# A change to a kernel

A Trainium2 kernel in raw Bass. Each change is traced through the code before it is run; then its result is given, and at the end why.

## The inputs

From the reference program:

~~~python
D_MODEL = 1024
BATCH = 1
SEQ = 1024
DEPTH = 1
MIX_WIDTH = D_MODEL
RWKV_WIDTH = MIX_WIDTH // 2
RWKV_HEAD_DIM = 64
RWKV_HEADS = RWKV_WIDTH // RWKV_HEAD_DIM
RWKV_DECAY_LORA = 64
RWKV_AAA_LORA = 64
RWKV_GATE_LORA = 128
RWKV_GN_EPS = 64e-5
GLA_WIDTH = MIX_WIDTH - RWKV_WIDTH
GLA_HEADS = 4
GLA_DV = GLA_WIDTH // GLA_HEADS
GLA_DK = GLA_DV // 2
GLA_KEY_WIDTH = GLA_HEADS * GLA_DK
GLA_GATE_LORA = 16
GLA_GATE_TEMP = 16.0
GLA_CHUNK = 64
CONV_WIDTH = 3
PLE_DIM = 256
D_FF = -(-8 * D_MODEL // (3 * 256)) * 256
NORM_EPS = 1e-6
RWKV_SPLITS = (RWKV_WIDTH, 2 * RWKV_WIDTH, 3 * RWKV_WIDTH,
               3 * RWKV_WIDTH + 2 * RWKV_DECAY_LORA,
               3 * RWKV_WIDTH + 2 * RWKV_DECAY_LORA + RWKV_AAA_LORA)
RWKV_IN_WIDTH = RWKV_SPLITS[-1] + RWKV_GATE_LORA
GLA_SPLITS = (2 * GLA_KEY_WIDTH + GLA_WIDTH, 2 * GLA_KEY_WIDTH + 2 * GLA_WIDTH)
GLA_IN_WIDTH = GLA_SPLITS[-1] + 2 * GLA_GATE_LORA
IN_WIDTH = RWKV_IN_WIDTH + GLA_IN_WIDTH
GRID_W = 64
def setup_inputs(seed=0):
    out = dict(first_inputs(seed))
    for name, value in second_inputs(seed + 1).items():
        if name != "x":
            out[name + "_2"] = value
    return out
def setup_inputs(seed=0):
    import zlib
    import numpy as np
    out = dict(_drawn_inputs(seed))
    spreads = {}
    factors = {'rwkv_ln_b': 5.857,
     'gla_a_up': 3.0,
     'ple_gate_b': 8.0,
     'ctx_2': 6.264,
     'c_ctx_2': 3.003,
     'b_ada_2': 3.407,
     'norm1_g_2': 8.0,
     'norm2_g_2': 22.074,
     'dw_bias_2': 36.919,
     'conv_ln_g_2': 51.803,
     'conv_ln_b_2': 47.371,
     'rpb_2': 25.1,
     'final_g_2': 21.769}
    for name, (base, spread) in spreads.items():
        noise = np.random.default_rng([zlib.crc32(name.encode()), seed]).standard_normal(out[name].shape)
        drawn = base * np.exp(spread * noise) if base else spread * noise
        out[name] = __import__('jax').numpy.asarray(drawn.astype(out[name].dtype))
    for name, factor in factors.items():
        out[name] = (out[name] * factor).astype(out[name].dtype)
    return out
~~~

## The kernel

This version passes the check below. Parts that the changes do not touch are left out, as marked.

~~~python
import math
from contextlib import ExitStack
import numpy as np
import concourse.bass as bass
from concourse import mybir
F32 = mybir.dt.float32
F32R = mybir.dt.float32r
ALU = mybir.AluOpType
ACTF = mybir.ActivationFunctionType
AX = mybir.AxisListType
PART = 128
TOK = 1024
HALF = 512
D = 1024
DC = D // PART
CH = 64
NBLK = TOK // PART
RW = 512
RPAIR = 4
LANES = 2 * RPAIR
# ... lines 21 to 27 stand in the diff
CTX = 256
HEADS = 8
GRID = 64
ROWS = TOK // GRID
WIN_R, WIN_C = 8, 16
RPB_R, RPB_C = 2 * WIN_R - 1, 2 * WIN_C - 1
# ... lines 34 to 37 left out
def constants():
    c = {}
    f = np.float32
    c["ident"] = np.eye(PART, dtype=f)
    t = np.arange(PART)
    same = (t[:, None] // CH) == (t[None, :] // CH)
    tri = np.zeros((2, PART, 2, PART), f)
    s, q = t[:, None], t[None, :]
    for d, (inc, exc) in enumerate((((s <= q), (s < q)), ((s >= q), (s > q)))):
# ... lines 47 to 66 stand in the diff
    m[:, 1, 0] = tt[:, None] > tt[None, :]
# ... lines 68 to 85 stand in the diff
    c["head_ones"] = hb.astype(f)
    c["head_sel"] = np.stack([t < CH, t >= CH], 1).astype(f)
    n = 16
    inv = (np.float32(10000.0) ** (-np.arange(n, dtype=f) / n)).astype(f)
    tok = np.arange(TOK)
    ch = np.arange(64)
    p = np.where((ch < 32)[:, None], (tok // GRID)[None, :], (tok % GRID)[None, :]).astype(f)
    ang = (p * inv[ch % n][:, None]).astype(f)
    sign = np.where((ch % 32) < 16, -1.0, 1.0).astype(f)[:, None]
    c["rope_cos"] = np.tile(np.cos(ang), (2, 1)).astype(f)
    c["rope_sin"] = np.tile(np.sin(ang) * sign, (2, 1)).astype(f)
    c["swap"] = (s == (q ^ 16)).astype(f)
    cs = np.clip(np.arange(GRID) - WIN_C // 2, 0, GRID - WIN_C)
    inside = (np.arange(GRID)[None, :] >= cs[:, None]) & (np.arange(GRID)[None, :] < cs[:, None] + WIN_C)
    c["col_mask"] = np.tile(np.where(inside, 0.0, NEG).astype(f), (2, 1))
    return c
class Count:
    real = False
    def __init__(self, nc, name, step):
        self.sem, self.step, self.n, self.at = nc.alloc_semaphore(name), step, 0, {}
    def one(self, *name):
        self.n += 1
        if name:
            self.at[name] = self.n
        return self.sem, self.step
# ... lines 111 to 123 left out
    def wait_ge(self, *marks):
        for counter, n in marks:
            if counter.real and n > self.seen.get(counter, 0):
                self.seen[counter] = n
                self.e.wait_ge(counter.sem, n * counter.step)
# ... lines 129 to 136 left out
def blk(n):
    return slice(n * PART, (n + 1) * PART)
def rep(ap, n):
    return ap.unsqueeze(1).to_broadcast([ap.shape[0], n] + list(ap.shape[1:]))
def rep_mid(ap, n):
    return ap.unsqueeze(2).to_broadcast([ap.shape[0], ap.shape[1], n, ap.shape[2]])
def rep_last(ap, n):
    return ap.to_broadcast([ap.shape[0], ap.shape[1], n])
H01 = [slice(0, 64), slice(64, 128)]
class Columns:
    def __init__(self):
        self.rows, self.at, self.n = [], {}, 0
    def add(self, name, ap2d):
        self.at[name] = self.n
        r = 0
        while r < ap2d.shape[0]:
            k = min(ap2d.shape[0] - r, PART - self.n % PART)
            self.rows.append((self.n, k, ap2d[r:r + k, :]))
            self.n += k
            r += k
class Kernel:
    def __init__(self, nc, ins, out):
# ... lines 159 to 161 left out
        self.act = self.engine("act", nc.scalar)
        self.dve = self.engine("dve", nc.vector)
        self.pool = self.engine("pool", nc.gpsimd)
        self.sp = self.engine("sp", nc.sync)
        self.engines = (self.pe, self.act, self.dve, self.pool, self.sp)
        self.t_misc, self.t_h, self.t_st, self.t_in = (self.transfer(n) for n in ("t_misc", "t_h", "t_st", "t_in"))
# ... lines 168 to 173 stand in the diff
        self.t_d = [self.transfer(f"t_d{n}") for n in range(2)]
        self.t_out = [self.transfer(f"t_out{n}") for n in range(2)]
        self.ps = nc.alloc_psum_tensor("ps", [PART, 8, HALF], F32)
        self.room, self.made, self.also = 0, 0, {}
        self.dram = {}
        for n, shape in (("h", (NBLK, PART, D)), ("rows", (4, D)), ("la", (NBLK, PART, 512)), ("sg", (2, NBLK + 1, PART, RW)), ("lo", (3, PART, TOK)),
                         ("nd", (2, LANES, PART, CH)), ("zd", (2, 8, 4, 2, 2, 16, 16)), ("v", (PART, 4, TOK)), ("y_gla", (PART, 4, TOK)),
                         ("rpb", (HEADS, RPB_R, GRID, PART))):
            self.dram[n] = nc.dram_tensor(f"{n}_dram", shape, F32, kind="Internal").ap()
# ... lines 183 to 186 left out
    def transfer(self, name):
        t = Count(self.nc, name, 16)
        self.counters.append(t)
        return t
    def sb(self, name, shape, dt=F32):
        n = 4
        for s in shape[1:]:
            n *= s
        self.made += 1
        t = self.nc.alloc_sbuf_tensor_at(f"{name}_{self.made}", shape, dt, offset=self.base + self.room)
        self.room += -(-n // 32) * 32
        assert self.base + self.room <= self.nc.sbuf_usable_end, (name, self.room)
        return t
# ... lines 200 to 204 left out
    def col(self, name, k=0, rows=PART):
        at = self.cols_at[name] + k
# ... lines 207 to 225 left out
        i, sb = self.i, self.sb
# ... lines 227 to 242 left out
        self.columns, self.cols_at, self.nt = c, c.at, -(-c.n // PART)
        self.base = -(-self.nc.sbuf_base // 32) * 32
        self.cols = sb("cols", [PART, self.nt * PART])
        self.ident, self.ones = sb("ident", [PART, PART]), sb("ones", [PART, PART])
# ... lines 247 to 250 left out
        self.rows = sb("rows", [PART, self.nt, PART])
        self.room = self.r0 = r0
        self.plan_block1()
        self.plan_tail()
    def plan_block1(self):
        sb = self.sb
        r0 = self.room
        self.room = self.nc.sbuf_usable_end // 32 * 32 - self.base - 20 * TOK
        self.aw, self.a_x, self.a_c = [sb("aw", [PART, HALF]) for k in range(4)], [sb("a_x", [PART, HALF]) for k in range(2)], [sb("a_c", [PART, HALF]) for k in range(2)]
        self.a_t = [sb("a_t", [PART, HALF]) for k in range(2)]
        self.room = r0
# ... lines 262 to 265 left out
        r2 = self.room
        self.room = r0
        self.B = sb("B1", [PART, DC, TOK])
        self.A = sb("A1", [PART, DC, TOK])
        self.room = r2
        self.g_qkv, self.g_gate = sb("g_qkv", [PART, 8, TOK]), sb("g_gate", [PART, 4, TOK])
        r3 = self.room
# ... lines 273 to 277 left out
        r5 = self.room
        self.g_la = sb("g_la", [PART, NBLK, 512])
        self.room = r3 - 4 * TOK * 4
        self.g_lb = sb("g_lb", [PART, NBLK, 512])
        self.room = r3 - 4 * TOK * 4
        self.x_w = [sb("x_w", [PART, DC, PART]) for k in range(2)]
# ... lines 284 to 296 stand in the diff
        self.room = r3 + 64 * TOK - 4 * TOK
        self.g_tmp = sb("g_tmp", [PART, 2, TOK])
        self.room = r2
        self.rkv = sb("r_rkv", [PART, 12, TOK])
        r4 = self.room
# ... lines 302 to 306 left out
        self.room = r4
# ... lines 308 to 313 left out
        self.room = r4
        self.tri, self.gram_mask = sb("tri", [PART, 2, 2 * PART]), sb("gram_mask", [PART, 2, 2, CH])
        self.lev_mask, self.eye, self.eye16 = sb("lev_mask", [PART, 2, 2, CH]), sb("eye", [PART, CH]), sb("eye16", [32, 2, 16, 16])
# ... lines 317 to 320 left out
        self.XT, self.S = ([sb(n, [PART, LANES, CH]) for k in range(2)] for n in ("s_XT", "s_S"))
        self.T, self.Rn, self.U = (sb(n, [PART, LANES, CH]) for n in ("s_T", "s_Rn", "s_U"))
        self.N16, self.Z16, self.tmp16 = sb("s_N16", [32, 2, 16, 16]), sb("s_Z16", [32, 2, 2, 16, 16]), sb("s_tmp16", [32, 128])
        self.F, self.last = [sb("s_F", [PART, LANES, 1]) for k in range(3)], sb("s_last", [PART, LANES, 1])
        self.room = r0 + 4 * TOK * 4
        self.NM, self.BK = [sb("s_NM", [PART, LANES, 2, CH]) for k in range(3)], sb("s_BK", [PART, LANES, 2, CH])
        self.room = r2 + 8 * TOK * 4
        self.VT = sb("s_VT", [PART, NSUB, 4, CH])
        self.room = r4
# ... lines 330 to 334 left out
        self.room = self.r0 + int(1024 * kb)
        return self.sb(name, shape, dt)
    def plan_tail(self):
        put, wide, rows = self.put, [PART, DC, TOK], [PART, NBLK, D]
        hf, row = [PART, DC, HALF], [PART, D]
        self.o_w, self.o_wh, self.ys = put(32, "o_w", [PART, DC, D]), put(140, "o_wh", [PART, DC, D], F32R), put(172, "ys_h", wide, F32R)
        self.o_wl, self.ys_l = put(32, "o_wl", [PART, DC, D], F32R), put(0, "ys_l", wide, F32R)
        self.H = put(64, "H", rows)
# ... lines 343 to 367 left out
        self.sc, self.P, self.PT = ([put(at + 3 * k, n, [PART, 768]) for k in range(2)] for n, at in (("sc", 0), ("P", 6), ("PT", 184)))
# ... lines 369 to 466 left out
        sp, w = self.sp, blocks[j]
# ... lines 468 to 488 left out
        pe, ps, begun = self.pe, self.ps, set()
# ... lines 490 to 515 left out
    def rsqrt_dve(self, tag, n, sums, op0, c0, op1=None, c1=None, src=None, dst=None):
# ... lines 517 to 547 left out
        sp = self.sp
        sp.e.dma_start(self.ident[:], self.i["k_ident"]).then_inc(*self.t_misc.one("ident"))
        sp.wait_ge(self.dve["zeroed"])
        for at, k, src in self.columns.rows:
# ... lines 552 to 590 left out
    def load_x_dve(self):
        dve, at = self.dve, self.cols_at["norm_mix_pre"]
# ... lines 593 to 607 left out
    def gla_in_sp(self):
        sp, i, blocks = self.sp, self.i, self.gla_blocks()
# ... lines 610 to 616 left out
        for d in range(2):
            sp.e.dma_start(self.g_aup[16 * d:16 * d + 16, 256 * d:256 * d + 256], i["gla_a_up"][0, d]).then_inc(*self.t_misc.one())
            sp.e.dma_start(self.g_ab[:, 256 * d:256 * d + 256], i["gla_a_b"][0, d:d + 1, :].to_broadcast([PART, 256])) \
                .then_inc(*self.t_misc.one("g_ab"))
# ... lines 621 to 627 left out
        sp.e.dma_start(self.dram["rpb"].rearrange("h r q c -> (h r) q c"), rep(self.rp[:], GRID)).then_inc(*self.t_h.one("rpb"))
        for j in range(7, 13):
            self.split_load_sp("g", self.w, blocks, j)
        sp.wait_ge(self.dve["la", 1])
        sp.e.dma_start(self.dram["la"].rearrange("n p c -> p n c"), self.g_la[:]).then_inc(*self.t_misc.one("la"))
        self.meet(sp, "gla_in", self.t_misc["la"], self.t_h["rpb"])
    def gla_in_pe(self):
        pe, blocks = self.pe, self.gla_blocks()
        def decays(t):
            pe.wait_ge(self.dve["alo"], self.t_misc["g_ab"], self.act["x_inv"])
# ... lines 638 to 641 left out
        after = {(j, 1): (lambda t=j - 2: decays(t)) for j in range(2, 6)}
        after[0, 1] = lambda: self.over_pe("x", NBLK, self.x_w[0][:].rearrange("p a b -> p (a b)"))
# ... lines 644 to 649 left out
    def gla_in_act(self):
        act, at, blocks = self.act, self.cols_at, self.gla_blocks()
        act.e.activation(self.cc[:, :, 0], self.cols[:, at["c_2"]:at["c_2"] + DC], ACTF.Silu).then_inc(*act.one())
        act.e.activation(self.cc[:, :, 1], self.cols[:, at["c_ctx"]:at["c_ctx"] + DC], ACTF.Silu).then_inc(*act.one("cc"))
# ... lines 654 to 660 left out
        act.e.activation(two(self.g_inv[:]), self.ps[:, 6:8, :], ACTF.Copy).then_inc(*act.one("x_inv"))
        act.wait_ge(act["cc"])
        hs = (slice(0, NBLK // 2), slice(NBLK // 2, NBLK))
        for j in range(13):
# ... lines 665 to 667 left out
            if 2 <= j < 10:
                act.wait_ge(self.dve["g_cv", j - 1])
                act.e.activation(self.g_qkv[:, j - 2, :], self.g_cv[(j - 1) % 2][:], ACTF.Silu).then_inc(*act.one("g_s", j - 1))
# ... lines 671 to 673 left out
            if j == 4:
                act.c.activation(self.g_qkv[:, 0:2, :], self.g_qkv[:, 0:2, :], ACTF.Copy, scale=CH ** -0.5).then_inc(*act.one())
            if j == 7:
                for n, h in enumerate(hs):
                    act.wait_ge(self.dve["lb", n])
                    act.e.activation(self.g_lb[:, h], self.g_lb[:, h], ACTF.Exp).then_inc(*act.one("lb", n))
# ... lines 680 to 686 left out
    def gla_in_dve(self):
        dve, blocks = self.dve, self.gla_blocks()
        la, lb = self.g_la, self.g_lb
# ... lines 690 to 701 left out
        for j in range(13):
            rows = 32 if j == 0 else PART
# ... lines 704 to 710 left out
            dve.c.tensor_tensor(two(to), self.bank2(j, rows), two(self.g_inv[0:rows]), ALU.mult).then_inc(*dve.one("g_read", j))
# ... lines 712 to 719 left out
            else:
                dve.at["g_cv", j] = dve.n
            for t in (2 * j - 4, 2 * j - 3) if 2 <= j < 6 else ():
                dve.wait_ge(self.pe["g_la", t], self.t_misc["g_ab"])
                dve.c.tensor_tensor(la[:, t], self.ps[:, 6 + t % 2, :], self.g_ab[:], ALU.add).then_inc(*dve.one("la0", t))
                dve.c.scalar_tensor_tensor(out=lb[:, t], in0=la[:, t], scalar=-1.0, in1=la[:, t], op0=ALU.mult, op1=ALU.min) \
                    .then_inc(*dve.one("lb", t // 4))
                dve.c.tensor_scalar(la[:, t], la[:, t], 0.0, None, ALU.min).then_inc(*dve.one())
            if j == 8:
                for n in range(2):
                    h = slice(4 * n, 4 * n + 4)
                    dve.wait_ge(self.act["ln", n])
                    dve.c.tensor_tensor(la[:, h], la[:, h], lb[:, h], ALU.subtract).then_inc(*dve.one("la", n))
            if j in (7, 8, 11):
                self.ada_bias_dve((7, 8, 11).index(j))
# ... lines 735 to 886 stand in the diff
        for h in range(4):
            pe.wait_ge(self.act["go_sq", h])
            self.token_sums_pe(self.g_tmp[:, h % 2, :], self.ones[:, 0:2], 16 * h, NBLK, "go_sums", h)
        for h in range(4):
            if h:
# ... lines 892 to 894 left out
    def gla_out_act(self):
        act = self.act
        for h in range(4):
            if h >= 2:
                act.wait_ge(self.pe["go_sums", h - 2])
            act.e.activation(self.g_tmp[:, h % 2, :], self.g_o[:, h, :], ACTF.Square).then_inc(*act.one("go_sq", h))
# ... lines 901 to 927 left out
    def rwkv_in_sp(self):
        sp, blocks = self.sp, self.rwkv_blocks()
# ... lines 930 to 932 left out
        sp.e.dma_start(self.dram["y_gla"], self.g_o[:]).then_inc(*self.t_keep.one("y_gla"))
# ... lines 934 to 936 left out
        sp.e.dma_start(self.dram["lo"][0], self.r_wlo[:]).then_inc(*self.t_st.one())
        sp.e.dma_start(self.dram["lo"][1, 0:CH], self.r_alo[:]).then_inc(*self.t_st.one())
        sp.e.dma_start(self.dram["lo"][2], self.r_sglo[:]).then_inc(*self.t_st.one("lo"))
# ... lines 940 to 944 left out
        after = {(j, 1): (lambda g=g: self.ada_sum_pe(g)) for g, j in zip(range(4, 11), (3, 5, 6, 8, 10, 11, 13))}
        after[0, 1] = lambda: self.over_pe("xr", NBLK, self.r_sh[1][:])
# ... lines 947 to 949 left out
    def rwkv_in_act(self):
        act, blocks = self.act, self.rwkv_blocks()
        act.wait_ge(self.pe["xr", "over"])
        act.e.activation(two(self.r_inv[:]), self.ps[:, 6:8, :], ACTF.Copy).then_inc(*act.one("xr_inv"))
# ... lines 954 to 967 left out
    def rwkv_in_dve(self):
# ... lines 969 to 974 left out
        for j in range(15):
            dst, mu, rows = self.rwkv_dst(j)
# ... lines 977 to 980 left out
            dve.c.tensor_tensor(two(z[0:rows, 1:TOK + 1]), self.bank2(j, rows), two(self.r_inv[0:rows]), ALU.mult).then_inc(*dve.one("r_read", j))
            dve.c.tensor_tensor(s[0:rows], z[0:rows, 0:TOK], z[0:rows, 2:TOK + 2], ALU.add).then_inc(*dve.one())
# ... lines 983 to 991 left out
    def rwkv_prep_sp(self):
        sp, i, sg = self.sp, self.i, self.dram["sg"]
        sp.e.dma_start(self.dram["v"], self.rkv[:, 8:12, :]).then_inc(*self.t_keep.one("v"))
        sp.wait_ge(self.dve["mod_rows"])
        sp.e.dma_start(self.dram["rows"].rearrange("r (c p) -> c r p", p=PART), self.mod_rows[:].rearrange("c (r p) -> c r p", p=PART)) \
            .then_inc(*self.t_b[0].one("rows"))
        for dst, src in ((self.r_wlo2[:], self.dram["lo"][0]), (self.r_alo2[:], self.dram["lo"][1, 0:CH]), (self.r_hsel[:], i["k_head_sel"]),
                         (self.r_aup[:], i["rwkv_a_up"][0])):
            sp.e.dma_start(dst, src).then_inc(*self.t_misc.one())
        sp.wait_ge(self.dve["wup0"])
        for d in range(2):
            sp.e.dma_start(self.r_wup[CH * d:CH * d + CH, d, :], i["rwkv_w_up"][0, d]).then_inc(*self.t_misc.one())
# ... lines 1004 to 1012 left out
        pe, ps = self.pe, self.ps
# ... lines 1014 to 1080 left out
        sp, i, sg, pe, dve = self.sp, self.i, self.dram["sg"], self.pe, self.dve
# ... lines 1082 to 1110 left out
    def hb(self, d, b, at=0):
# ... lines 1112 to 1130 left out
    def rwkv_scan_pe(self):
        pe, act, dve, ps = self.pe, self.act, self.dve, self.ps
# ... lines 1133 to 1141 left out
        for u in range(-2, NSUB):
            n, m = u + 2, u + 1
            if u >= 0:
                tok = [w[0] // CH for w in self.gla_where(u // 2, u % 2)]
                S, XT, AR, BKT, MM, NM = self.S[u % 2], self.XT[u % 2], self.AR[u % 3], self.BKT[u % 3], self.MM[u % 3], self.NM[u % 3]
# ... lines 1147 to 1222 left out
    def rwkv_scan_act(self):
        pe, act, dve, ps = self.pe, self.act, self.dve, self.ps
        L = [slice(0, 4), slice(4, 8)]
# ... lines 1226 to 1261 left out
    def substitute_dve(self, n):
# ... lines 1263 to 1267 left out
        N, Z = self.N16[:, 0], self.Z16[:, 0, 1]
        def both(x, second, first, rest):
            return bass.AP(tensor=x.tensor, offset=x.offset + first, ap=[x.ap[0], [second - first, 2]] + rest)
        for s in range(15):
# ... lines 1272 to 1274 left out
            rows = both(Z, zn + (q + 1) * 16, p, [[16, k], [1, s + 1]])
# ... lines 1276 to 1280 left out
    def rwkv_scan_dve(self):
        pe, act, dve, ps = self.pe, self.act, self.dve, self.ps
        L = [slice(0, 4), slice(4, 8)]
# ... lines 1284 to 1288 left out
        def products(n):
            t, AR, F = n // 2, self.AR[n % 3], self.F[n % 3]
            where = self.gla_where(t, n % 2)
            for d in range(2):
                tok, s = where[d]
                tc, W = slice(s * CH, (s + 1) * CH), slice(tok, tok + CH)
                last = s * CH + (CH - 1 if d == 0 else 0)
# ... lines 1296 to 1305 left out
                dve.c.tensor_copy(self.last[:, L[d]], self.Ei[:, L[d], last:last + 1]).then_inc(*dve.one("pr", n, d))
        products(0)
        for u in range(-2, NSUB):
# ... lines 1309 to 1315 left out
            if u >= 0:
                S, Sn = self.S[u % 2], self.S[(u + 1) % 2]
                for d in range(2):
                    dve.wait_ge(pe["ss", u, d])
                    dve.e.tensor_tensor(Sn[:, L[d]], S[:, L[d]], self.hb(d, 3), ALU.add).then_inc(*dve.one("S", u, d))
# ... lines 1321 to 1328 left out
            if u >= 0:
                for d in range(2):
                    tok = self.gla_where(u // 2, u % 2)[d][0]
                    yv = self.B[:, 0:4, tok:tok + CH]
# ... lines 1333 to 1351 left out
        sp, i = self.sp, self.i
# ... lines 1353 to 1366 left out
    def low_in_place(self, eng, low, x, high, *name):
        eng.e.tensor_tensor(low, x, high.bitcast(F32), ALU.subtract).then_inc(*eng.one(*name))
# ... lines 1369 to 1434 left out
        pe, act, dve, ps = self.pe, self.act, self.dve, self.ps
# ... lines 1436 to 1470 left out
        act.e.activation(junk, x, ACTF.Square, accum_out=self.st[:, 0, c]).then_inc(*act.one(tag, "sq", t))
# ... lines 1472 to 1509 left out
        sp, i = self.sp, self.i
# ... lines 1511 to 1577 left out
    def mlp_sp(self, tag, f, nblk, ups, down, first, rows=lambda: None):
        sp, pe = self.sp, self.pe
# ... lines 1580 to 1599 left out
    def part_act(self, high, x, *name):
        self.act.e.activation(high, x, ACTF.Copy).then_inc(*self.act.one(*name))
    def part_dve(self, low, x, high, *name):
        self.dve.e.tensor_tensor(low, x, high.bitcast(F32), ALU.subtract).then_inc(*self.dve.one(*name))
    def mlp_pe(self, tag, f, nblk, nb, x, read, turn, ready, between=lambda: None):
        pe, act, dve, ps = self.pe, self.act, self.dve, self.ps
# ... lines 1606 to 1660 left out
        last = downs(nblk - 1)
# ... lines 1662 to 1700 left out
    def mlp_dve(self, tag, f, nblk, finish, hidden, add, early, tail=lambda t: None):
# ... lines 1702 to 1760 left out
        sp, i, pe = self.sp, self.i, self.pe
# ... lines 1762 to 1962 left out
    def ada_gain_dve(self):
        dve, at = self.dve, self.cols_at
        for k, (g, sc, who) in enumerate((("norm1_g_2", 8, 0), ("norm1_g_2", 8, 1), ("norm2_g_2", 32, 0))):
# ... lines 1966 to 1972 left out
        sp, i, pe, act, dve = self.sp, self.i, self.pe, self.act, self.dve
# ... lines 1974 to 2020 left out
        pe, ps, act, dve = self.pe, self.ps, self.act, self.dve
# ... lines 2022 to 2024 left out
        after = {(j, 0): (lambda j=j: self.context_product_pe(j)) for j in range(12, 20)}
        after[0, 0] = lambda: self.hx_turn_pe(NBLK - 2)
        after[1, 0] = lambda: self.hx_turn_pe(NBLK - 1)
        after[1, 1] = self.context_pe
# ... lines 2029 to 2111 left out
        act, pe, dve, ps = self.act, self.pe, self.dve, self.ps
# ... lines 2113 to 2182 left out
        sp = self.sp
# ... lines 2184 to 2186 left out
    def attention_pe(self):
        pe, act, dve, ps = self.pe, self.act, self.dve, self.ps
# ... lines 2189 to 2207 left out
        def values(t, u):
            pr, rs = u % 4, self.windows(t)[u // 4][0]
# ... lines 2210 to 2239 left out
    def attention_act(self):
        pe, act, dve, ps = self.pe, self.act, self.dve, self.ps
# ... lines 2242 to 2262 left out
        def folded(t, n):
            act.wait_ge(pe["fold", t, n])
            tok = (2 * t + n) * GRID
            act.e.activation(self.Ya[:, :, tok:tok + GRID], ps[:, 7, 256 * n:256 * n + 256].rearrange("p (u c) -> p u c", u=4), ACTF.Copy) \
                .then_inc(*act.one("Y", t, n))
        for t in range(NBLK):
            for n in range(2):
                tok = (2 * t + n) * GRID
# ... lines 2271 to 2286 left out
    def attention_dve(self):
        pe, act, dve, ps = self.pe, self.act, self.dve, self.ps
# ... lines 2289 to 2291 left out
        for pr in range(4):
# ... lines 2293 to 2321 left out
        for t in range(NBLK):
            for n in range(2):
                tok = (2 * t + n) * GRID
# ... lines 2325 to 2338 left out
        sp, i = self.sp, self.i
# ... lines 2340 to 2368 left out
        dve, bank = self.dve, self.hn_bank(t)
# ... lines 2370 to 2435 left out
    def mlp2_sp(self):
        w1, w2 = self.i["w_mlp1_2"][0], self.i["w_mlp2_2"][0]
        def rows():
# ... lines 2439 to 2487 left out
        sp, out = self.sp, self.out.rearrange("b (n p) c -> n p (b c)", p=PART)
# ... lines 2489 to 2510 left out
~~~

## The check

Each version is built for the chip and then run in the instruction-level simulator with its race detector on. The run must end, and the outputs must be finite and agree with the reference within bounds. A version can fail by a data race, a semaphore race, a deadlock, NaN or inf, wrong values, a read of memory that it has not written, or a refusal by the build. The simulator fills memory that was never written with NaN and refuses most reads of bytes that still belong to an earlier tile.

## Change 1, to the kernel above

~~~diff
--- before.py
+++ after.py
@@ -21,7 +21,7 @@
 LEVELS = 6
 NSUB = 16
 GPAIR = 2
-GLEV = LEVELS + 1
+GLEV = LEVELS
 GSLOT = GLEV + 2
 DFF = 2816
 DFF2 = 4096
@@ -47,20 +47,22 @@
         tri[d, :, 0] = DECAY * np.where(same, inc.astype(f) - 0.5, 0)
         tri[d, :, 1] = DECAY * np.where(same, exc.astype(f) - 0.5, 0)
     c["tri"] = np.ascontiguousarray(tri.transpose(1, 0, 2, 3)).reshape(PART, -1)
-    g = np.zeros((2, PART, GSLOT, PART), f)
+    tt = np.arange(CH)
+    g, gm = np.zeros((2, CH, GSLOT, CH), f), np.zeros((2, CH, GLEV * CH + 1), f)
     for d in range(2):
-        pos = (t % CH) if d == 0 else (CH - 1 - t % CH)
+        pos = tt if d == 0 else CH - 1 - tt
         ps, pq = pos[:, None], pos[None, :]
-        for lev in range(1, GLEV):
-            w = 2 ** (lev - 1)
+        for lev in range(GLEV):
+            w = 2 ** lev
             mid = (pq // (2 * w)) * 2 * w + w
-            m = np.where(pq >= mid, (ps >= mid) & (ps <= pq), (ps > pq) & (ps < mid))
-            g[d, :, lev] = m & same
-        g[d, :, GLEV] = (ps <= pq) & same
-        g[d, :, GLEV + 1] = (ps > pq) & same
+            g[d, :, lev] = np.where(pq >= mid, (ps >= mid) & (ps <= pq), (ps > pq) & (ps < mid))
+            gm[d, :, lev * CH:(lev + 1) * CH] = (ps // (2 * w) == pq // (2 * w)) & (ps < mid) & ((pq >= mid) | ((ps == pq) & (pq == mid - 1)))
+        g[d, :, GLEV] = ps <= pq
+        g[d, :, GLEV + 1] = ps > pq
+        gm[d, :, GLEV * CH] = pos == CH - 1
     g /= 16.0
-    c["gsum"] = np.ascontiguousarray(g.transpose(1, 0, 2, 3)).reshape(PART, -1)
-    tt = np.arange(CH)
+    c["gsum"] = np.tile(g.transpose(1, 0, 2, 3).reshape(CH, -1), (2, 1))
+    c["gla_mask"] = np.tile(gm.transpose(1, 0, 2).reshape(CH, -1), (2, 1))
     m = np.zeros((CH, 2, 2, CH), f)
     m[:, 0, 0] = tt[:, None] < tt[None, :]
     m[:, 0, 1] = tt[:, None] <= tt[None, :]
@@ -68,18 +70,14 @@
     m[:, 1, 1] = tt[:, None] >= tt[None, :]
     c["gram_mask"] = np.tile(m.reshape(CH, -1), (2, 1))
     lm = np.zeros((CH, LEVELS, 2, CH), f)
-    gm = np.zeros((CH, 2, GLEV, CH), f)
     for d in range(2):
         pos = tt if d == 0 else CH - 1 - tt
-        gm[:, d, 0] = np.eye(CH)
         for lev in range(LEVELS):
             w = 2 ** lev
             blk = pos // (2 * w)
             late = (pos % (2 * w)) >= w
             lm[:, lev, d] = (blk[:, None] == blk[None, :]) & late[:, None] & ~late[None, :]
-            gm[:, d, lev + 1] = (blk[:, None] == blk[None, :]) & ~late[:, None] & late[None, :]
     c["lev_mask"] = np.tile(lm.reshape(CH, -1), (2, 1))
-    c["gla_mask"] = np.tile(gm.reshape(CH, -1), (2, 1))
     c["eye16"] = np.tile(np.eye(16, dtype=f).reshape(1, 1, 256), (32, 2, 1)).reshape(32, 512)
     c["stack_eye"] = np.tile(np.eye(CH, dtype=f), (2, 1))
     hb = (t[:, None] // CH) == (t[None, :] // CH)
@@ -168,6 +166,7 @@
         self.t_n, self.t_z, self.t_keep = (self.transfer(n) for n in ("t_n", "t_z", "t_keep"))
         self.t_k, self.t_r = ([self.transfer(f"{n}{k}") for k in range(8)] for n in ("t_k", "t_r"))
         self.t_b = [self.transfer(f"t_b{k}") for k in range(4)]
+        self.t_lat = [self.transfer(f"t_lat{k}") for k in range(2)]
         self.t_x = [self.transfer(f"t_x{k}") for k in range(3)]
         self.t_a = [self.transfer(f"t_a{k}") for k in range(4)]
         self.t_w = [self.transfer(f"t_w{n}") for n in range(2)]
@@ -284,13 +283,25 @@
         self.room = r5
         self.x_row = [sb("x_row", [PART, D]) for k in range(3)]
         self.room = r3
-        self.gsum, self.gmask = sb("gsum", [PART, 2, GSLOT, PART]), sb("gmask", [PART, 2, GLEV, CH])
-        self.g_lat, self.g_E = sb("g_lat", [PART, 2, 256]), sb("g_E", [PART, 4, GSLOT, PART])
-        self.g_Qs, self.g_Qe = sb("g_Qs", [PART, 4, GLEV, CH]), sb("g_Qe", [PART, 4, PART])
-        self.g_Kb = sb("g_Kb", [PART, 4, GLEV + 1, PART])
-        self.g_VT, self.g_KeT, self.g_VP = (sb(n, [PART, 4, PART]) for n in ("g_VT", "g_KeT", "g_VP"))
-        self.g_SM, self.g_Pc = sb("g_SM", [PART, 4, GLEV, CH]), sb("g_Pc", [PART, 4, CH])
-        self.g_Pb, self.g_S = sb("g_Pb", [PART, 4, PART]), sb("g_S", [PART, 4, PART])
+        self.g_VT = sb("g_VT", [PART, NSUB, 2, PART])
+        self.g_Qs, self.g_Kb = ([sb(n, [PART, 4, GLEV, CH]) for k in range(2)] for n in ("g_Qs", "g_Kb"))
+        r6 = self.room
+        self.g_SM = [sb("g_SM", [PART, 2, GLEV * CH + 1]) for d in range(2)]
+        self.g_qe = [sb("g_qe", [PART, 4, CH]) for k in range(3)]
+        self.g_ke, self.g_KeT, self.g_P = ([sb(n, [PART, 4, CH]) for k in range(2)] for n in ("g_ke", "g_KeT", "g_P"))
+        self.g_S = [sb("g_S", [PART, 4, PART]) for k in range(2)]
+        self.gsum, self.gmask, self.g_eye = sb("gsum", [PART, 2, GSLOT * CH], F32R), sb("gmask", [PART, 2, GLEV * CH + 1]), sb("g_eye", [PART, CH])
+        r7 = self.room
+        self.g_lat = [sb("g_lat", [PART, 2, 256]) for k in range(2)]
+        self.g_lah = [sb("g_lah", [PART, 2, 256], F32R) for k in range(2)]
+        self.g_last = [sb("g_last", [PART, 4, 1]) for k in range(3)]
+        self.room = r7
+        self.g_lal = [sb("g_lal", [PART, 2, 256], F32R) for k in range(2)]
+        self.room = r6
+        self.gsum_raw = sb("gsum_raw", [PART, 2 * GSLOT * CH])
+        self.room = r2 + 4 * 4 * TOK
+        self.g_E = [sb("g_E", [PART, 4, GSLOT, CH]) for k in range(2)]
+        self.room = r3 + 75 * TOK + TOK // 2
         self.g_o = sb("g_o", [PART, 4, TOK])
         self.room = r3 + 17 * TOK * 4 + 256
         self.rp = sb("b_rp", [HEADS * RPB_R, PART])
@@ -735,152 +746,191 @@
         self.ada_bias_dve(3)
         self.meet(dve, "gla_in")
     def gla_scan_sp(self):
-        sp, i = self.sp, self.i
-        sp.e.dma_start(self.gsum[:].rearrange("p a b c -> p (a b c)"), i["k_gsum"]).then_inc(*self.t_misc.one())
-        sp.e.dma_start(self.gmask[:].rearrange("p a b c -> p (a b c)"), i["k_gla_mask"]).then_inc(*self.t_misc.one("gmask"))
+        sp, i, la = self.sp, self.i, self.dram["la"]
+        sp.e.dma_start(self.g_eye[:], i["k_stack_eye"]).then_inc(*self.t_misc.one())
+        sp.e.dma_start(self.gsum_raw[:], i["k_gsum"]).then_inc(*self.t_misc.one())
+        sp.e.dma_start(self.gmask[:].rearrange("p a c -> p (a c)"), i["k_gla_mask"]).then_inc(*self.t_misc.one("gmask"))
         for t in range(NBLK):
-            if t:
-                sp.wait_ge(self.pe["gs", t - 1, 1, 1])
-            sp.e.dma_start(self.g_lat[:, 0, :], self.dram["la"][t, :, 0:256]).then_inc(*self.t_in.one())
-            sp.e.dma_start(self.g_lat[:, 1, :], self.dram["la"][7 - t, :, 256:512]).then_inc(*self.t_in.one("lat", t))
+            if t >= 2:
+                sp.wait_ge(self.pe["g_sum", 2 * t - 3, 1, 1])
+            sp.e.dma_start(self.g_lat[t % 2][:, 0, :], la[t, :, 0:256]).then_inc(*self.t_lat[t % 2].one())
+            sp.e.dma_start(self.g_lat[t % 2][:, 1, :], la[NBLK - 1 - t, :, 256:512]).then_inc(*self.t_lat[t % 2].one("lat", t))
         self.meet(sp, "gla_scan")
     @staticmethod
     def gla_where(t, sub):
         return [(t * PART + sub * CH, sub), ((NBLK - 1 - t) * PART + (1 - sub) * CH, 1 - sub)]
+    @staticmethod
+    def gla_chunk(u):
+        return (u, NSUB - 1 - u)
+    def gla_tokens(self, u, d):
+        at = self.gla_chunk(u)[d] * CH
+        return slice(at, at + CH)
+    def gla_out_of(self, u, d):
+        return self.g_o[:].rearrange("p (l h) t -> p h l t", h=2)[:, :, :, self.gla_tokens(u, d)]
+    def gla_made(self, d):
+        return self.ps[:, 6:8, PART * d:PART * (d + 1)].rearrange("p h (l t) -> p h l t", t=CH)
+    def gla_sums_pe(self, g, pr):
+        pe, t = self.pe, g // 2
+        pe.wait_ge(self.pool["lal", t])
+        for d in range(2):
+            rows = H01[self.gla_chunk(g)[d] % 2]
+            if pr:
+                pe.wait_ge(self.act["g_E", g, 0, d])
+            elif g:
+                pe.wait_ge(self.act["g_E", g - 1, 1, d])
+            pe.e.matmul(self.ps[:, d, :], self.g_lah[t % 2][rows, d, blk(pr)], self.gsum[rows, d, :], start=True, stop=False)
+            pe.e.matmul(self.ps[:, d, :], self.g_lal[t % 2][rows, d, blk(pr)], self.gsum[rows, d, :], start=False, stop=True) \
+                .then_inc(*pe.one("g_sum", g, pr, d))
     def gla_scan_pe(self):
         pe, act, dve, pool, ps = self.pe, self.act, self.dve, self.pool, self.ps
-        pe.wait_ge(self.t_misc["gmask"], dve["gla0"], pool["Kb0"])
-        for t in range(NBLK):
-            pe.wait_ge(self.t_in["lat", t])
-            if t:
-                pe.wait_ge(dve["S", t - 1, 1, 1])
-            for d in range(2):
-                for pr in range(2):
-                    for s in range(2):
-                        mm = pe.e.matmul(ps[:, 4 * d + 2 * pr + s, :], self.g_lat[:, d, blk(pr)], self.gsum[:, d, 1 + 4 * s:5 + 4 * s, :],
+        for b in range(NBLK):
+            for c in range(2):
+                for l in range(2):
+                    for h, H in enumerate(H01):
+                        at = c * 256 + l * PART
+                        mm = pe.e.matmul(ps[H, b, at:at + PART], self.g_qkv[:, 4 + 2 * l + h, (2 * b + c) * CH:(2 * b + c + 1) * CH], self.ident[:],
                                          start=True, stop=True)
-                    mm.then_inc(*pe.one("gs", t, d, pr))
-            for sub in range(2):
+            mm.then_inc(*pe.one("g_VT", b))
+        pe.wait_ge(act["gsum"], act["g_VT", 3], dve["g_VT", 7], self.t_misc["gmask"])
+        for u in range(-2, NSUB):
+            n, g = u + 1, u + 2
+            if g < NSUB:
+                self.gla_sums_pe(g, 0)
+            if u >= 0:
+                qe, S, P, KeT, chunk = self.g_qe[u % 3], self.g_S[u % 2], self.g_P[u % 2], self.g_KeT[u % 2], self.gla_chunk(u)
+                if u:
+                    pe.wait_ge(act["g_o", u - 1] if u - 1 < NBLK else dve["g_o", u - 1])
                 for d in range(2):
-                    pe.wait_ge(pool["ke", t, sub, d], act["vd", t, sub, d], act["E", t, d, 1])
-                    if sub:
-                        pe.wait_ge(dve["S", t, 0, d])
+                    pe.wait_ge(pool["g_qe", u, d], dve["g_S", u - 1, d])
+                    pe.wait_ge(dve["g_P", u, d])
                     for l in range(2):
-                        pe.e.transpose(ps[:, 4 * d, blk(l)], self.g_Kb[:, 2 * d + l, GLEV, :], self.ident[:])
+                        for h, H in enumerate(H01):
+                            at = ps[:, 6 + h, PART * d + CH * l:PART * d + CH * (l + 1)]
+                            pe.e.matmul(at, S[H, 2 * d + l, :], qe[H, 2 * d + l, :], start=True, stop=False)
+                            mm = pe.e.matmul(at, self.g_VT[H, chunk[d], l, :], P[H, 2 * d + l, :], start=False, stop=True)
+                mm.then_inc(*pe.one("g_oo", u))
+                for d in range(2) if u + 1 < NSUB else ():
                     for l in range(2):
-                        tr = pe.e.transpose(ps[:, 4 * d, 256 + l * PART:256 + (l + 1) * PART], self.g_VT[:, 2 * d + l, :], self.ident[:])
-                    tr.then_inc(*pe.one("tr", t, sub, d))
+                        for H in H01:
+                            mm = pe.e.matmul(ps[H, 6 + d, 256 + PART * l:256 + PART * (l + 1)], KeT[H, 2 * d + l, :], self.g_VT[H, chunk[d], l, :],
+                                             start=True, stop=True)
+                if u + 1 < NSUB:
+                    mm.then_inc(*pe.one("g_kv", u))
+            if g < NSUB:
+                self.gla_sums_pe(g, 1)
+            if 0 <= n < NSUB:
+                ke, Qs, Kb = self.g_ke[n % 2], self.g_Qs[n % 2], self.g_Kb[n % 2]
                 for d in range(2):
-                    pe.wait_ge(pool["qe", t, sub, d], dve["kd", t, sub, d])
+                    last = self.gla_tokens(n, d).start + (CH - 1, 0)[d]
+                    pe.wait_ge(pool["g_Qs", n, d], dve["g_Kb", n, d])
+                    if n:
+                        pe.wait_ge(dve["g_sm", n - 1, d])
+                    for l in range(2):
+                        for H in H01:
+                            pe.e.matmul(ps[H, 2 + 2 * d + l, 448:512], ke[H, 2 * d + l, :], self.g_eye[H, :], start=True, stop=True)
                     for l in range(2):
                         for v in range(GLEV):
                             for H in H01:
-                                mm = pe.e.matmul(ps[H, 4 * d + 1 + l, v * CH:(v + 1) * CH], self.g_Kb[:, 2 * d + l, v, H], self.g_Qs[:, 2 * d + l, v, :],
-                                                 start=True, stop=True)
-                    mm.then_inc(*pe.one("sc", t, sub, d))
-                for d in range(2):
-                    pe.wait_ge(act["VP", t, sub, d], act["Pb", t, sub, d])
-                    for l in range(2):
-                        pe.e.matmul(ps[:, 4 * d + 3, 256 + l * PART:256 + (l + 1) * PART], self.g_KeT[:, 2 * d + l, :], self.g_VP[:, 2 * d + l, :],
-                                    start=True, stop=True)
-                    for l in range(2):
-                        at = ps[:, 4 * d + 3, blk(l)]
-                        pe.e.matmul(at, self.g_VP[:, 2 * d + l, :], self.g_Pb[:, 2 * d + l, :], start=True, stop=False)
-                        mm = pe.e.matmul(at, self.g_S[:, 2 * d + l, :], self.g_Qe[:, 2 * d + l, :], start=False, stop=True)
-                    mm.then_inc(*pe.one("oo", t, sub, d))
+                                pe.e.matmul(ps[H, 2 + 2 * d + l, v * CH:(v + 1) * CH], Kb[H, 2 * d + l, v, :], Qs[H, 2 * d + l, v, :], start=True, stop=True)
+                        for H in H01:
+                            mm = pe.e.matmul(ps[H, 2 + 2 * d + l, GLEV * CH:GLEV * CH + 1], ke[H, 2 * d + l, :], self.g_qkv[H, l, last:last + 1],
+                                             start=True, stop=True)
+                    mm.then_inc(*pe.one("g_sc", n, d))
         self.meet(pe, "gla_scan")
+    def gla_high_act(self, t):
+        act = self.act
+        act.wait_ge(self.t_lat[t % 2]["lat", t])
+        if t >= 2:
+            act.wait_ge(self.pe["g_sum", 2 * t - 3, 1, 1])
+        self.part_act(self.g_lah[t % 2][:], self.g_lat[t % 2][:], "lah", t)
+    def gla_low_pool(self, t):
+        self.pool.wait_ge(self.act["lah", t])
+        self.low_in_place(self.pool, self.g_lal[t % 2][:], self.g_lat[t % 2][:], self.g_lah[t % 2][:], "lal", t)
     def gla_scan_act(self):
-        pe, act, dve, ps = self.pe, self.act, self.dve, self.ps
-        L = [slice(0, 2), slice(2, 4)]
-        act.wait_ge(dve["gla0"])
-        for t in range(NBLK):
-            if t:
-                act.wait_ge(dve["S", t - 1, 1, 1], self.pool["qe", t - 1, 1, 1])
-            for d in range(2):
-                for pr in range(2):
-                    b = 4 * d + 2 * pr
-                    act.wait_ge(pe["gs", t, d, pr])
-                    act.e.activation(self.g_E[:, 2 * d + pr, 1:GSLOT, :].rearrange("p a b -> p (a b)"),
-                                     ps[:, b:b + 2, :].rearrange("p a b -> p (a b)"), ACTF.Exp).then_inc(*act.one("E", t, d, pr))
-            for sub in range(2):
-                where = self.gla_where(t, sub)
-                for d in range(2):
-                    W = slice(where[d][0], where[d][0] + CH)
-                    if sub:
-                        act.wait_ge(pe["oo", t, 0, d])
-                    elif t:
-                        act.wait_ge(pe["oo", t - 1, 1, d])
-                    act.e.activation(self.g_VT[:, L[d]].rearrange("p l (h t) -> p (l h) t", h=2), self.g_qkv[:, 4:8, W], ACTF.Copy) \
-                        .then_inc(*act.one("vd", t, sub, d))
-                for d in range(2):
-                    act.wait_ge(pe["tr", t, sub, d])
-                    act.e.activation(self.g_KeT[:, L[d]].rearrange("p a b -> p (a b)"), ps[:, 4 * d, 0:256], ACTF.Copy).then_inc(*act.one())
-                    act.e.activation(self.g_VP[:, L[d]].rearrange("p a b -> p (a b)"), ps[:, 4 * d, 256:512], ACTF.Copy) \
-                        .then_inc(*act.one("VP", t, sub, d))
-                for d in range(2):
-                    act.wait_ge(dve["Pc", t, sub, d])
-                    for H in H01:
-                        act.e.activation(self.g_Pb[H, L[d], H], self.g_Pc[H, L[d]], ACTF.Copy).then_inc(*act.one("Pb", t, sub, d))
+        pe, act, dve, pool, ps = self.pe, self.act, self.dve, self.pool, self.ps
+        self.gla_high_act(0)
+        act.wait_ge(self.t_misc["gmask"])
+        self.part_act(self.gsum[:].rearrange("p a c -> p (a c)"), self.gsum_raw[:], "gsum")
+        for b in range(4):
+            act.wait_ge(pe["g_VT", b])
+            act.e.activation(self.g_VT[:, 2 * b:2 * b + 2].rearrange("p c l v -> p (c l v)"), ps[:, b, :], ACTF.Copy).then_inc(*act.one("g_VT", b))
+        act.wait_ge(pe["g_VT", NBLK - 1])
+        for u in range(-2, NSUB):
+            g = u + 2
+            for pr in range(2):
+                for d in range(2) if g < NSUB else ():
+                    act.wait_ge(pe["g_sum", g, pr, d])
+                    if g >= 2:
+                        act.wait_ge(dve["g_Kb", g - 2, d], pool["g_qe", g - 2, d])
+                    act.e.activation(self.g_E[g % 2][:, 2 * d + pr].rearrange("p a b -> p (a b)"), ps[:, d, :], ACTF.Exp).then_inc(*act.one("g_E", g, pr, d))
+                if pr == 0 and 0 <= u < NBLK:
+                    act.wait_ge(dve["g_S", u, 1])
+                    for d in range(2):
+                        act.e.activation(self.gla_out_of(u, d), self.gla_made(d), ACTF.Copy) \
+                            .then_inc(*act.one("g_o", u))
+            if u % 2 and (u + 3) // 2 < NBLK:
+                self.gla_high_act((u + 3) // 2)
         self.meet(act, "gla_scan")
     def gla_scan_pool(self):
         pe, act, dve, pool = self.pe, self.act, self.dve, self.pool
         L = [slice(0, 2), slice(2, 4)]
-        pool.e.memset(self.g_Kb[:], 0.0).then_inc(*pool.one("Kb0"))
-        pool.wait_ge(dve["gla0"], pool["Kb0"])
-        for t in range(NBLK):
-            for sub in range(2):
-                where = self.gla_where(t, sub)
-                for d in range(2):
-                    tok, u = where[d]
-                    W, eu = slice(tok, tok + CH), self.g_E[:, L[d], :, u * CH:(u + 1) * CH]
-                    pool.wait_ge(act["E", t, d, 1])
-                    if sub or t:
-                        pool.wait_ge(pe["oo", t - 1 + sub, 1 - sub, d])
-                    for H in H01:
-                        pool.e.tensor_tensor(self.g_Kb[H, L[d], GLEV, H], self.g_qkv[H, 2:4, W], eu[H, :, GLEV + 1], ALU.mult) \
-                            .then_inc(*pool.one("ke", t, sub, d))
-                    for H in H01:
-                        pool.e.tensor_tensor(self.g_Qe[H, L[d], H], self.g_qkv[H, 0:2, W], eu[H, :, GLEV], ALU.mult) \
-                            .then_inc(*pool.one("qe", t, sub, d))
+        self.gla_low_pool(0)
+        for g in range(NSUB):
+            if g % 2 and (g + 1) // 2 < NBLK:
+                self.gla_low_pool((g + 1) // 2)
+            for d in range(2):
+                W, E = self.gla_tokens(g, d), self.g_E[g % 2][:, L[d]]
+                last = (CH - 1, 0)[d]
+                pool.wait_ge(act["g_E", g, 1, d])
+                if g >= 2:
+                    pool.wait_ge(pe["g_sc", g - 2, d])
+                pool.e.tensor_tensor(self.g_ke[g % 2][:, L[d]], self.g_qkv[:, 2:4, W], E[:, :, GLEV + 1], ALU.mult).then_inc(*pool.one())
+                pool.e.tensor_tensor(self.g_Qs[g % 2][:, L[d]], rep_mid(self.g_qkv[:, 0:2, W], GLEV), E[:, :, 0:GLEV], ALU.mult).then_inc(*pool.one("g_Qs", g, d))
+                if g >= 3:
+                    pool.wait_ge(dve["g_S", g - 3, d])
+                pool.e.tensor_copy(self.g_last[g % 3][:, L[d]], E[:, :, GLEV, last:last + 1]).then_inc(*pool.one())
+                pool.e.tensor_tensor(self.g_qe[g % 3][:, L[d]], self.g_qkv[:, 0:2, W], E[:, :, GLEV], ALU.mult).then_inc(*pool.one("g_qe", g, d))
         self.meet(pool, "gla_scan")
     def gla_scan_dve(self):
-        pe, act, dve, ps = self.pe, self.act, self.dve, self.ps
+        pe, act, dve, pool, ps = self.pe, self.act, self.dve, self.pool, self.ps
         L = [slice(0, 2), slice(2, 4)]
-        for x in (self.g_Qe[:], self.g_Pb[:], self.g_S[:], self.g_o[:]):
-            dve.e.memset(x, 0.0).then_inc(*dve.one())
-        dve.e.memset(self.g_E[:, :, 0, :], 1.0).then_inc(*dve.one("gla0"))
-        dve.wait_ge(self.pool["Kb0"], self.t_misc["gmask"], dve["gla0"])
-        for t in range(NBLK):
-            for sub in range(2):
-                where = self.gla_where(t, sub)
+        dve.e.memset(self.g_S[0][:], 0.0).then_inc(*dve.one("g_S", -1, 0))
+        dve.at["g_S", -1, 1] = dve.n
+        for b in range(4, NBLK):
+            dve.wait_ge(pe["g_VT", b])
+            dve.e.tensor_copy(self.g_VT[:, 2 * b:2 * b + 2].rearrange("p c l v -> p (c l v)"), ps[:, b, :]).then_inc(*dve.one("g_VT", b))
+        dve.wait_ge(act["gsum"], self.t_misc["gmask"])
+        for u in range(-2, NSUB):
+            n, g = u + 1, u + 2
+            if 0 <= u < NSUB - 1:
+                dve.wait_ge(pe["g_kv", u])
                 for d in range(2):
-                    tok, u = where[d]
-                    W, eu = slice(tok, tok + CH), self.g_E[:, L[d], :, u * CH:(u + 1) * CH]
-                    dve.wait_ge(act["E", t, d, 1])
-                    if sub or t:
-                        dve.wait_ge(pe["oo", t - 1 + sub, 1 - sub, d])
-                    dve.e.tensor_tensor(self.g_Qs[:, L[d]], rep_mid(self.g_qkv[:, 0:2, W], GLEV), eu[:, :, 0:GLEV], ALU.mult).then_inc(*dve.one())
-                    for H in H01:
-                        dve.e.tensor_tensor(self.g_Kb[H, L[d], 0:GLEV, H], rep_mid(self.g_qkv[H, 2:4, W], GLEV), eu[H, :, 0:GLEV], ALU.mult) \
-                            .then_inc(*dve.one("kd", t, sub, d))
+                    dve.wait_ge(pool["g_qe", u, d])
+                    for l in range(2 * d, 2 * d + 2):
+                        dve.c.scalar_tensor_tensor(out=self.g_S[(u + 1) % 2][:, l, :], in0=self.g_S[u % 2][:, l, :], scalar=self.g_last[u % 3][:, l],
+                                                   in1=ps[:, 6 + d, 256 + PART * (l % 2):256 + PART * (l % 2 + 1)], op0=ALU.mult, op1=ALU.add).then_inc(*dve.one("g_S", u, d))
+            if u >= NBLK:
+                dve.wait_ge(pe["g_oo", u])
                 for d in range(2):
-                    dve.wait_ge(pe["sc", t, sub, d])
-                    dve.e.tensor_tensor(self.g_SM[:, L[d]].rearrange("p l v t -> p l (v t)"), ps[:, 4 * d + 1:4 * d + 3, 0:GLEV * CH],
-                                        rep(self.gmask[:, d].rearrange("p v t -> p (v t)"), 2), ALU.mult).then_inc(*dve.one())
-                    if sub or t:
-                        dve.wait_ge(act["Pb", t - 1 + sub, 1 - sub, d])
-                    dve.c.tensor_reduce(self.g_Pc[:, L[d]], self.g_SM[:, L[d]].rearrange("p l v t -> p l t v"), AX.X, ALU.add) \
-                        .then_inc(*dve.one("Pc", t, sub, d))
-                for d in range(2):
-                    tok, u = where[d]
-                    last = u * CH + (CH - 1 if d == 0 else 0)
-                    yv = self.g_o[:, :, tok:tok + CH]
-                    dve.wait_ge(pe["oo", t, sub, d])
-                    dve.c.tensor_tensor(yv, yv, ps[:, 4 * d + 3, 0:256].rearrange("p (a t) -> p a t", t=CH), ALU.add).then_inc(*dve.one())
-                    dve.e.tensor_tensor(self.g_S[:, L[d]], self.g_S[:, L[d]], rep_last(self.g_E[:, L[d], GLEV, last:last + 1], PART), ALU.mult) \
-                        .then_inc(*dve.one())
-                    dve.c.tensor_tensor(self.g_S[:, L[d]], self.g_S[:, L[d]], ps[:, 4 * d + 3, 256:512].rearrange("p (a b) -> p a b", a=2), ALU.add) \
-                        .then_inc(*dve.one("S", t, sub, d))
+                    y = self.gla_out_of(u, d)
+                    dve.wait_ge(act["g_o", NSUB - 1 - u])
+                    dve.e.tensor_tensor(y, y, self.gla_made(d), ALU.add).then_inc(*dve.one("g_o", u))
+            for d in range(2) if 0 <= n < NSUB else ():
+                SM, P, banks = self.g_SM[d], self.g_P[n % 2][:, L[d]], slice(2 + 2 * d, 4 + 2 * d)
+                last = (CH - 1, 0)[d]
+                dve.wait_ge(pe["g_sc", n, d])
+                dve.e.tensor_copy(self.g_KeT[n % 2][:, L[d]], ps[:, banks, 448:512]).then_inc(*dve.one())
+                dve.c.tensor_tensor(SM[:], ps[:, banks, 0:GLEV * CH + 1], rep(self.gmask[:, d], 2), ALU.mult).then_inc(*dve.one("g_sm", n, d))
+                a, b, c = (SM[:, :, k * 2 * CH:(k + 1) * 2 * CH] for k in range(3))
+                dve.c.tensor_tensor(a, a, b, ALU.add).then_inc(*dve.one())
+                dve.c.tensor_tensor(a, a, c, ALU.add).then_inc(*dve.one())
+                dve.c.tensor_tensor(P, a[:, :, 0:CH], a[:, :, CH:2 * CH], ALU.add).then_inc(*dve.one())
+                dve.c.tensor_tensor(P[:, :, last:last + 1], P[:, :, last:last + 1], SM[:, :, GLEV * CH:GLEV * CH + 1], ALU.add).then_inc(*dve.one("g_P", n, d))
+            for d in range(2) if g < NSUB else ():
+                W = self.gla_tokens(g, d)
+                dve.wait_ge(act["g_E", g, 1, d])
+                dve.e.tensor_tensor(self.g_Kb[g % 2][:, L[d]], rep_mid(self.g_qkv[:, 2:4, W], GLEV), self.g_E[g % 2][:, L[d], 0:GLEV], ALU.mult) \
+                    .then_inc(*dve.one("g_Kb", g, d))
         self.meet(dve, "gla_scan")
     def gla_out_pe(self):
         pe = self.pe
~~~

### Trace

1. The diff, hunk by hunk.
- `GLEV` goes from 7 to 6, so `GSLOT` = 8.
- `constants`: `gsum` becomes [128, 2·8·64]; `gla_mask` becomes [128, 2·385].
- The old `gm` is removed from the `lm` loop.
- A new semaphore pair `t_lat[0..1]` is added.
- `plan_block1`: new SBUF layout from `r3`. `gsum_raw` sits at `r6`, `g_lat`/`g_lah`/`g_last` and `g_lal` both start at `r7`, `g_E` at `r2 + 16·TOK`, `g_o` at `r3 + 75.5·TOK`.
- The five `gla_scan_*` streams are rewritten as a pipeline; those of PE, ACT and DVE run over u = -2..15. PSUM banks 0-1 hold sums, 2-5 scores, 6-7 outputs and kv.

2. SBUF offsets from `r3`, bytes per partition.
- `g_VT` 16384; `g_Qs`, `g_Kb` 4 × 6144 = 24576, so r6 = 40960.
- `g_SM` 2 × 3104 (3080 rounded) ends at 47168; `g_qe` 3072 ends at 50240; `g_ke`, `g_KeT`, `g_P` 6144 end at 56384; `g_S` 4096 ends at 60480.
- `gsum` 4096, `gmask` 3104, `g_eye` 256 give r7 = 67936.
- `g_lat` 67936..72032, `g_lah` 72032..76128, `g_last` 76128..76224. `g_o` starts at 77312, clear of them.
- `rp` at 69888 lies under `g_lat`. Its store is closed by `self.meet(sp, "gla_in", ..., self.t_h["rpb"])`.

3. Is the alias of `g_lal[k]` onto `g_lat[k]` ordered? Both are 2048 bytes from r7, so they coincide exactly.
- Chain: DMA, then `gla_high_act` (waits `t_lat["lat", t]`), then `gla_low_pool` (waits `act["lah", t]`, subtracts in place), then PE (waits `pool["lal", t]`).
- Block t serves g = 2t and 2t+1. The reload for t waits `pe["g_sum", 2t-3, 1, 1]`, the last reader of block t-2: t=2 waits g=1, t=7 waits g=11. The same wait guards `g_lah`.
- Each slot has its own semaphore: t=0 needs 32, t=2 needs 64, and the t=2 DMAs are issued only after t=0 was consumed. No other increments can meet either wait.

4. `gsum_raw` (40960..45056) lies under `g_SM`. ACT reads it in `part_act(..., "gsum")`, and DVE passes `dve.wait_ge(act["gsum"], ...)` before any `SM` write. `t_misc["gmask"]` names the last of the three DMAs, so the full count is required.

5. `g_E` at r2 + 16384, 2 × 8192 bytes, covers `g_qkv[:, 4:8]`, the values. Their only reader is PE's `g_VT` matmuls, and ACT passes `act.wait_ge(pe["g_VT", NBLK - 1])` before its first `g_E` write. The Trainium skill, "TensorE: Matmul & The Clock Gate", states that matmuls complete in program order, so that mark covers all eight banks. For reuse, `g >= 2` waits `dve["g_Kb", g-2, d]` and `pool["g_qe", g-2, d]`, the last readers on each engine.

6. The F32R sums. `matmul(ps[:, d, :], g_lah[rows, d, blk(pr)], gsum[rows, d, :])` has K=64, M=128, N=512, one bank. `g_lah` and `gsum` are written by ACT and `g_lal` by pool, so no F32R destination is a DMA. Bank d is rewritten only after `act["g_E", g, 0, d]` or `act["g_E", g-1, 1, d]`. For g=0 the wait on `act["g_VT", 3]` frees banks 0-1.

7. Row tiles. The Trainium skill, "PSUM — Partial Sum Buffer", warns that different row tiles must not write one bank at once, with a measured error for one bank × quadrant.
- Output matmuls: H selects bank 6+h, so the row tiles are split by bank.
- kv and score matmuls: row tile H writes partitions H, so the quadrants are disjoint, though the bank is shared.
- Do the `g_oo` and `g_kv` groups meet? The last `g_oo` matmul is rows 64-127 into bank 7. The next, kv with d=0, writes bank 6 from rows 0-63, directly after an h=0 write from the same row tile two matmuls earlier. The rows 64-127 kv writes bank 6, partitions 64-127, where rows 0-63 wrote three matmuls before, with no wait between. At u=15 kv is skipped, and between trips the `g_o` wait intervenes. This exposure depends on PE overlap and stays open as a possible bank conflict.

8. Banks 6-7 across engines.
- u=0: PE writes `g_oo`, then `g_kv`. DVE reads columns 256+ after `pe["g_kv", 0]`. ACT reads after `dve["g_S", 0, 1]`. PE at u=1 waits `act["g_o", 0]`; the name is set twice, so it holds the d=1 count.
- u=8: PE waits `act["g_o", 7]`. DVE does `g_S` after `g_kv`, then adds; PE at u=9 waits `dve["g_o", 8]`.
- u=15: DVE waits `pe["g_oo", 15]`.
- `g_o` coverage: ACT writes chunks u and 15-u for u<8, all sixteen. DVE at u≥8 adds into chunks u and 15-u after `act["g_o", 15-u]`, the trip that wrote both.

9. Score banks 2-5 and their operands.
- PE for n waits `dve["g_sm", n-1, d]`, which follows the `g_KeT` copy through `dve.c`. The body of `.c` is left out.
- Columns 0..384 and 448..511 are all written before DVE reads them.
- `g_Kb[g%2]`: DVE waited `pe["g_sc", g-1, d]` earlier in the same trip, which covers g-2.
- `g_P[n%2]` and `g_KeT[n%2]` were read by PE at u=n-2, before `g_sc` n in PE order.
- `g_S[(u+1)%2]` was read by `g_oo` u-1, before `g_kv` u.
- `g_qe[g%3]`, `g_last[g%3]`: pool waits `dve["g_S", g-3, d]`; g=15 needs u=12, which exists.

10. Deadlock. PE at u=0 waits `act["g_E", 1, 1, d]` (ACT u=-1), `pool["g_qe", 0]` and `dve["g_P", 0]` (DVE u=-1). Sums (2,1) wait `g_E(2,0)`, which ACT issues before its `g_S` wait. `lah` 1 comes at the end of ACT u=-1 and needs no PE mark. Pool's `lal` 1 precedes g=1 and needs only that. `lah` 2 (u=1) waits g=1. PE's `g_sc` for n=1 waits pool g=1, which needs ACT u=-1. Every wait points backward.

11. Values. Rows are key position ps, columns query position pq.
- Off-diagonal: at the level where ps < mid ≤ pq, the exponents sum over (ps, pq], as required.
- Diagonal: the term needs pq = mid-1 and ps < mid, where the slot sum over (pq, mid) is empty, so E = 1. `mid` is computed for pq's own block. Position 0 matches at lev 0 only (at lev 1, mid-1 = 1). Position 1 matches at lev 1, position 2 at lev 0, position 3 at lev 2. Each position matches at exactly the level equal to its count of trailing ones.
- Position 63 has six trailing ones and no level. The extra column supplies it: `ke` at the last position has E = 1, times raw q at `last`, masked by `pos == CH-1`, added into `P[:, :, last]`.
- `gsum` entries are 0 or 1/16, exact in F32R; high plus low parts restore `la`.
- Heads: `g_VT[H, chunk, l]` comes from `g_qkv[:, 4+2l+h]`, and `gla_out_of` maps head 2l+h to bank 6+h. `rows` follows chunk parity, and block 7-t matches chunk 15-g.
- The six levels are summed as a+b+c, then the two halves.

12. Weighing. No certain fault was found. The possible ones are the unsynchronised row-tile writes into banks 6-7 (step 7) and a builder refusal of the F32R operands (step 6). The riskiest new access is `g_E` written over the value rows, closed by `act.wait_ge(pe["g_VT", NBLK - 1])`. The forecast is a pass.

Verdict before the run: it passes the check (chance of passing: 66 in 100).

### Result

The version passed the check.

## Why change 1 passed

A near version failed with a data race:

~~~text
PsumBankConflict: PSUM bank conflict (core 0): PE WRITE(ps) and the earlier PE WRITE(ps) both use PSUM bank 6, partitions 0-31, and nothing orders them: the earlier instruction is PE instruction #889 and engine PE is only synchronized with PE instructions through #851. PSUM collision: two Tensor Engine matmuls from different row tiles (stationary operands at SBUF partitions 0 and 64, tiling mode 64x128) write the same PSUM bank quadrant (partitions 0-127 and 0-127) without ordering. The PE array runs different row tiles of one tiling mode concurrently; on trn2 this is NRT error 1004 (PSUM_COLLISION) at 4 or more fp32 columns per matmul and silently wrong sums at 1-2 columns.
[cut]
~~~

From that version to this one (the hunks that bear on the fault; one other is left out):

~~~diff
--- before.py
+++ after.py
@@ -766,4 +766,8 @@
         at = self.gla_chunk(u)[d] * CH
         return slice(at, at + CH)
+    def gla_out_of(self, u, d):
+        return self.g_o[:].rearrange("p (l h) t -> p h l t", h=2)[:, :, :, self.gla_tokens(u, d)]
+    def gla_made(self, d):
+        return self.ps[:, 6:8, PART * d:PART * (d + 1)].rearrange("p h (l t) -> p h l t", t=CH)
     def gla_sums_pe(self, g, pr):
         pe, t = self.pe, g // 2
@@ -802,5 +806,5 @@
                     for l in range(2):
                         for h, H in enumerate(H01):
-                            at = ps[:, 6, 256 * d + PART * l + CH * h:256 * d + PART * l + CH * (h + 1)]
+                            at = ps[:, 6 + h, PART * d + CH * l:PART * d + CH * (l + 1)]
                             pe.e.matmul(at, S[H, 2 * d + l, :], qe[H, 2 * d + l, :], start=True, stop=False)
                             mm = pe.e.matmul(at, self.g_VT[H, chunk[d], l, :], P[H, 2 * d + l, :], start=False, stop=True)
@@ -809,5 +813,5 @@
                     for l in range(2):
                         for H in H01:
-                            mm = pe.e.matmul(ps[H, 7, 256 * d + PART * l:256 * d + PART * (l + 1)], KeT[H, 2 * d + l, :], self.g_VT[H, chunk[d], l, :],
+                            mm = pe.e.matmul(ps[H, 6 + d, 256 + PART * l:256 + PART * (l + 1)], KeT[H, 2 * d + l, :], self.g_VT[H, chunk[d], l, :],
                                              start=True, stop=True)
                 if u + 1 < NSUB:
@@ -861,7 +865,7 @@
                     act.e.activation(self.g_E[g % 2][:, 2 * d + pr].rearrange("p a b -> p (a b)"), ps[:, d, :], ACTF.Exp).then_inc(*act.one("g_E", g, pr, d))
                 if pr == 0 and 0 <= u < NBLK:
-                    act.wait_ge(pe["g_oo", u])
+                    act.wait_ge(dve["g_S", u, 1])
                     for d in range(2):
-                        act.e.activation(self.g_o[:, :, self.gla_tokens(u, d)], ps[:, 6, 256 * d:256 * d + 256].rearrange("p (a t) -> p a t", t=CH), ACTF.Copy) \
+                        act.e.activation(self.gla_out_of(u, d), self.gla_made(d), ACTF.Copy) \
                             .then_inc(*act.one("g_o", u))
             if u % 2 and (u + 3) // 2 < NBLK:
~~~

The exposed place is the `g_oo` group in `gla_scan_pe`. Its stationary operands `S[H, ...]` and `g_VT[H, ...]` start at partition 0 or 64 and have 128 columns, so both row tiles write all four quadrants, with no wait between `h` = 0 and 1. The message gives the rule: row tiles of one tiling mode run concurrently and must not write one bank quadrant unordered. The Trainium skill, "PSUM — Partial Sum Buffer", says the same.

`at = ps[:, 6 + h, ...]` gives each row tile its own bank. The near version had `ps[:, 6, 256 * d + PART * l + CH * h:...]`: disjoint columns, one bank. That fits "bank 6", "partitions 0 and 64" and "64x128", and #889, which the message calls the earlier instruction, fits an `h` = 0 matmul of this group, with an `h` = 1 matmul as the later write.

`gla_made` reads the new layout. The kv results move to `ps[H, 6 + d, 256 + ...]`, where DVE reads them, so ACT now waits on `dve["g_S", u, 1]` before reading banks 6-7.

The kv matmuls still follow `g_oo` writes of the other row tile in those banks with no wait. Their stationary `KeT[H, ...]` is 64 by 64, likely a different tiling mode and so outside the stated rule. On a chip: not run.

The trace in hindsight. The forecast was right. Step 7 decided it: "H selects bank 6+h"; step 8 closed the ACT and DVE reads.

Step 7 miscounts twice. "Two matmuls earlier" is three back, and "three matmuls before" is four back, since the two `h` = 1 matmuls lie between. It overlooks the 64-column `KeT` operand against the 128-column `g_oo` operands, and the mirror case in bank 7 at d = 1.

The run shows that the checker accepts that `g_oo`/kv pair and that the build accepts the F32R operands; it settles neither for the chip.

Steps 2 and 9 rested on the left-out bodies of `meet` and `.c`; "exact in F32R" in step 11 was a guess.

To carry over. When matmuls with 64-row stationary operands at partitions 0 and 64 follow each other without a wait, work out bank, quadrants and tile shape for each: two row tiles of one tiling mode that write the same quadrants need separate banks, or a wait or an explicit drain between them, and disjoint columns do not help. After moving outputs between banks, recheck which engines now read the same bank.
